# A change to a kernel

A Trainium2 kernel in Tile. Each change is traced through the code before it is run; then its result is given, and at the end why.

## The inputs

From the reference program:

~~~python
D_MODEL = 1024
BATCH = 1
SEQ = 512
DEPTH = 2
GRID_W = 64
CTX_LEN = 256
N_MIXERS = 4
QBLOCK = 128
ROPE_BASE = 10000.0
LN_EPS = 1e-5
RMS_EPS = 1e-6
NEG_INF = -1e30
DEEPNORM_ALPHA = (2.0 * DEPTH) ** 0.25
DEEPNORM_BETA = (8.0 * DEPTH) ** -0.25
MLA_HEADS = 16
MLA_NOPE_DIM = 64
MLA_ROPE_DIM = 32
MLA_V_DIM = 64
MLA_Q_LORA = 384
MLA_KV_LORA = 256
NA_HEADS = 16
NA_HEAD_DIM = 64
NA_ROWS = 8
NA_COLS = 16
NA_QCOLS = 16
NA_KCOLS = 32
DIFF_HEADS = 8
DIFF_HEAD_DIM = 64
SWA_HEADS = 16
SWA_KV_HEADS = 4
SWA_HEAD_DIM = 64
SWA_WINDOW = 128
FFN_HIDDEN = 2816
FFN_CONV = 3
kernel_name = 'hybrid_diffusion_prefix_trunk'
~~~

The reference program's inputs, by name, type and shape:

~~~text
x: float32 [1, 512, 1024]
c: float32 [1, 1024]
ctx: float32 [1, 256, 1024]
c_ctx: float32 [1024]
ada_w: float32 [2, 1024, 6144]
ada_b: float32 [2, 6144]
ln1_g: float32 [2, 1024]
ln1_b: float32 [2, 1024]
ln2_g: float32 [2, 1024]
ln2_b: float32 [2, 1024]
ffn_w_in: float32 [2, 1024, 5632]
ffn_conv_w: float32 [2, 3, 5632]
ffn_conv_b: float32 [2, 5632]
ffn_w_out: float32 [2, 2816, 1024]
mla_w_in: float32 [1, 1024, 672]
mla_q_norm: float32 [1, 384]
mla_kv_norm: float32 [1, 256]
mla_w_qb: float32 [1, 384, 1536]
mla_w_kvb: float32 [1, 256, 2048]
mla_w_o: float32 [1, 1024, 1024]
na_w_qkv: float32 [1, 1024, 3072]
na_rpb: float32 [1, 16, 15, 31]
na_w_o: float32 [1, 1024, 1024]
diff_w_qkv: float32 [0, 1024, 3072]
diff_lambda: float32 [0, 4, 64]
diff_subln: float32 [0, 128]
diff_w_o: float32 [0, 1024, 1024]
swa_w_qkv: float32 [0, 1024, 1536]
swa_sinks: float32 [0, 16]
swa_w_o: float32 [0, 1024, 1024]
~~~

## The kernel

This version passes the check below. Parts that the changes do not touch are left out, as marked.

~~~python
from contextlib import ExitStack
import concourse.bass as bass
import concourse.tile as tile
from concourse import mybir
from concourse.masks import make_identity
from concourse._compat import with_exitstack
F32 = mybir.dt.float32
F32R = mybir.dt.float32r
AF = mybir.ActivationFunctionType
ALU = mybir.AluOpType
AX = mybir.AxisListType
PSUM = bass.MemoryType.PSUM
DRAM = bass.MemoryType.DRAM
D = 1024
S = 512
C = 256
T = S + C
NH = 16
KD = D // 128
FC = 22
ALPHA = 4.0 ** 0.25
LN_EPS = 1e-5
RMS_EPS = 1e-6
MLA_SCALE = 96.0 ** -0.5
NA_SCALE = 64.0 ** -0.5
GEOM = (0, 1, 1, 2)
BAND = (0, 64, 192, 256)
NVK = ((0, 1), (6, 7), (7, 8), (2, 3))
RPB = 15 * 31
PAD = 32
def f(ap):
    return ap.bitcast(F32)
def chunks(ap, k):
    return ap.rearrange("p (k n) -> p k n", k=k)
@with_exitstack
def trunk(ctx, tc, x, cx, cc, ada_w, ada_b, vec, ln1_g, ln1_b, ln2_g, ln2_b, w_in, w_out, m_in, m_qb,
# ... lines 37 to 39 left out
    def pool(name, bufs=1, side=None, space=None):
        kw = {}
        if side:
            kw["side"] = side
        if space is not None:
            kw["space"] = space
        es = ExitStack()
        p = es.enter_context(tc.tile_pool(name=name, bufs=bufs, **kw))
        return p, es.close
# ... lines 49 to 58 left out
    def bank2(name):
        return pp.tile([128, 2, 512], F32, name=name, tag="sc", bufs=2)
    def bank(name, shape, tag="pj"):
        return pp.tile(shape, F32, name=name, tag=tag, bufs=2)
    vt = const.tile([128, vec.shape[1]], F32, name="vt")
    cct = const.tile([128, KD, 2], F32, name="cct")
    nc.sync.dma_start(cct, cc)
    nc.sync.dma_start(vt, vec)
    ident = const.tile([128, 128], F32, name="ident")
    make_identity(nc, ident)
    sil = const.tile([128, KD, 32], F32, name="sil")
    nc.vector.memset(sil, 0.0)
    nc.scalar.activation(sil[:, :, 0:2], cct, AF.Silu)
    mhalf = const.tile([128, 1], F32, name="mhalf")
    nc.vector.memset(mhalf, -0.5)
    fmp = const.tile([128, 2, 3, 2, 16], F32, name="fmp")
    comb = const.tile([128, 3, 2, 2, 8], F32, name="comb")
    QN, KN, LNV, CW, CB = 0, 3, 5, 5 + 64, 5 + 64 + 264
    def lnv(layer, which):
        return vt[:, LNV + (layer * 4 + which) * 8:LNV + (layer * 4 + which) * 8 + 8]
    gates = dram.tile([2, 2, 2, D], F32, name="gates")
    resid = dram.tile([3, T, D], F32, name="resid")
    rp = dram.tile([NH * RPB + 2 * PAD], F32, name="rp")
    zrow = const.tile([1, PAD], F32, name="zrow")
    nc.vector.memset(zrow, 0.0)
    def load(src, n=2048):
        raw = rawp.tile([128, 2048], F32, name="raw", tag="raw", bufs=2)
        last_load[0] = nc.sync.dma_start(raw[:, :n], src).ins
        return raw
    last_load = [None]
    def unit(src, n=2048, p=None, tag="w", bufs=3, eng="p", size=None):
        raw = load(src, n)
        p = p or stream
        hi = p.tile([128, size or 2048], F32R, name=tag + "h", tag=tag + "h", bufs=bufs)
        lo = p.tile([128, size or 2048], F32R, name=tag + "l", tag=tag + "l", bufs=bufs)
        for a in range(0, n, 1024):
            b = min(a + 1024, n)
            nc.scalar.copy(hi[:, a:b], raw[:, a:b])
        for i, a in enumerate(range(0, n, 512)):
            b = min(a + 512, n)
            e = nc.gpsimd if eng == "p" or (eng == "m" and i % 3 == 0) else nc.vector
            e.tensor_tensor(lo[:, a:b], raw[:, a:b], f(hi[:, a:b]), op=ALU.subtract)
        return hi, lo
    def mm3(ps, ah, al, bh, bl, start, stop):
        nc.tensor.matmul(ps, ah, bh, start=start, stop=False)
        nc.tensor.matmul(ps, ah, bl, start=False, stop=False)
        nc.tensor.matmul(ps, al, bh, start=False, stop=stop)
    ada_sb = {}
    def ada_begin(layer, g):
        sb = adap.tile([128, 512], F32, name="adasb", tag="adasb", bufs=1)
        src = bass.AP(tensor=ada_b.tensor, offset=ada_b.offset + (layer * 3 + g) * 2048,
                      ap=[[512, 4], [0, 32], [1, 512]])
        nc.sync.dma_start(sb, src)
        ada_sb[layer, g] = sb
    def ada_rows(layer, g, k0, k1):
        sb = ada_sb[layer, g]
        ps = bank("adaps", [128, 512])
        for k in range(k0, k1):
            raw = load(ada_w[layer, g, k])
            for j in range(4):
                nc.tensor.matmul(ps[32 * j:32 * j + 32, :], sil[:, k, :], raw[:, 512 * j:512 * j + 512],
                                 start=(k == k0), stop=(k == k1 - 1), tile_position=(0, 32 * j),
                                 skip_group_check=True)
        nc.vector.tensor_tensor(sb, ps, sb, op=ALU.add)
# ... lines 123 to 135 left out
    def ada_pieces():
        for layer, g in ((0, 1), (0, 2), (1, 0), (1, 1), (1, 2)):
            for k in range(0, KD, 2):
                def piece(layer=layer, g=g, k=k):
                    if k == 0:
                        ada_begin(layer, g)
                    ada_rows(layer, g, k, k + 2)
                yield piece
            yield lambda layer=layer, g=g: ada_end(layer, g)
    def combine(slot, layer, which, sc, sh):
        for s in range(2):
            a1 = small.tile([128, 8], F32, name="a1", tag="a1")
            nc.vector.tensor_scalar(a1, sc[:, s], 1.0, None, op0=ALU.add)
            nc.vector.tensor_tensor(comb[:, slot, s, 0], lnv(layer, which), a1, op=ALU.mult)
            nc.vector.tensor_tensor(a1, lnv(layer, which + 1), a1, op=ALU.mult)
            nc.vector.tensor_tensor(comb[:, slot, s, 1], a1, sh[:, s], op=ALU.add)
    def bcast(p, src, tag):
        t = p.tile([128, D], F32, name="bc_" + tag, tag=tag, bufs=1)
        nc.sync.dma_start(t, src.to_broadcast([128, D]))
        return t
    opool, close_o = pool("o0", side="left")
    o = opool.tile([128, 8, T], F32, name="o")
    cpool, close_c = pool("c0", side="right")
    cqh = cpool.tile([128, 3, T], F32R, name="cqh")
    cql = cpool.tile([128, 3, T], F32R, name="cql")
    ckh = cpool.tile([128, 2, T], F32R, name="ckh")
    ckl = cpool.tile([128, 2, T], F32R, name="ckl")
    kph = cpool.tile([128, T], F32R, name="kph")
    kpl = cpool.tile([128, T], F32R, name="kpl")
# ... lines 165 to 169 left out
    kct = p0.tile([128, 4, 2, 16], F32, name="kct")
# ... lines 171 to 173 left out
    def load_x(t):
        xt = p0.tile([128, D], F32, name="xt", tag="xt", bufs=2)
        nc.sync.dma_start(xt, x[t * 128:t * 128 + 128] if t < 4 else cx[(t - 4) * 128:(t - 4) * 128 + 128])
        for hf in range(2):
            tr = bank("xtr", [128, 4, 128], "tr")
            for i in range(4):
                k = hf * 4 + i
                nc.tensor.transpose(tr[:, i, :], xt[:, k * 128:k * 128 + 128], ident)
            nc.scalar.copy(xT[:, hf * 4:hf * 4 + 4, t * 128:t * 128 + 128], tr)
    load_x(0)
    load_x(1)
    for c0, c1 in ((0, 3), (3, 6), (6, 8)):
# ... lines 186 to 190 left out
    sc1 = p0.tile([128, 2, 8], F32, name="sc1")
    nc.vector.tensor_scalar(sc1, fmp[:, 0, 0, :, 8:16], 1.0, None, op0=ALU.add)
    sh1 = fmp[:, 0, 0, :, 0:8]
    for t in range(6):
# ... lines 195 to 199 left out
        ah, al = (p0.tile([128, KD, 128], F32R, name="a" + i, tag="a" + i, bufs=3) for i in "hl")
# ... lines 201 to 211 left out
        junk = p0.tile([128, 384], F32, name="junk", tag="junk", bufs=2)
        ss = small.tile([128, 2], F32, name="ss", tag="ss")
# ... lines 214 to 218 left out
        nt = p0.tile([128, 5, 128], F32, name="nt", tag="nt", bufs=2)
        nc.scalar.activation(nt[:, 0:3], pq, AF.Copy, scale=ss[:, 0:1])
        nc.scalar.activation(nt[:, 3:5], pk[:, :256], AF.Copy, scale=ss[:, 1:2])
        ke = p0.tile([128, 4, 32], F32, name="ke", tag="ke", bufs=2)
        if t < 4:
            x1, x2 = pk[:, 256:272], pk[:, 272:288]
            co, si = kct[:, t, 0], kct[:, t, 1]
            kw = p0.tile([128, 4, 16], F32, name="kw", tag="kw", bufs=2)
# ... lines 227 to 230 left out
            for i in range(4):
                nc.gpsimd.tensor_tensor(ke[:, i, 0:16], kw[:, 0], kw[:, 1], op=ALU.subtract)
                nc.gpsimd.tensor_tensor(ke[:, i, 16:32], kw[:, 2], kw[:, 3], op=ALU.add)
        else:
            nc.gpsimd.memset(ke, 0.0)
            nc.vector.tensor_copy(ke[:, 0], pk[:, 256:288])
            nc.vector.tensor_copy(ke[:, 2], pk[:, 256:288])
        t1 = bank("t1", [128, 4, 128], "tr")
        t2 = bank("t2", [128, 4, 128], "tr")
        for i in range(5):
            nc.tensor.transpose((t1 if i < 3 else t2)[:, i % 3, :], nt[:, i], ident)
        nc.tensor.transpose(t2[:, 2, :], ke.rearrange("p a b -> p (a b)"), ident)
        for i in range(5):
# ... lines 244 to 254 left out
    cst = p1.tile([128, 2, S], F32, name="cst")
    nc.sync.dma_start(cst, cs)
    kt = [[[p1.tile([128, T], F32R, name=f"k{par}{b}{n}") for n in "hl"] for par in range(2)] for b in range(2)]
    for b in range(2):
        for par, rows in ((0, slice(64, 128)), (1, slice(0, 64))):
            nc.gpsimd.tensor_copy(kt[b][par][0][rows], f(kph[rows]))
            nc.vector.tensor_copy(kt[b][par][1][rows], f(kpl[rows]))
    vts, qs, es, pts, wkv, wqb, raws = {}, {}, {}, {}, {}, {}, {}
    def w_load(g, which):
        src = m_kvb if which == "k" else m_qb
        for part in range(2 if which == "k" else 3):
            raw = p1.tile([128, 512], F32, name="wr", tag="wr", bufs=3)
            nc.sync.dma_start(raw, src[g, :, part * 512:part * 512 + 512])
            raws[g, which, part] = raw
    def w_split(g, which, part, eng=None):
        n = 1024 if which == "k" else 1536
        if part == 0:
            d = wkv if which == "k" else wqb
            d[g] = [p1.tile([128, n], F32R, name="w" + which + i, tag="w" + which + i, bufs=1) for i in "hl"]
        hi, lo = (wkv if which == "k" else wqb)[g]
        sl = slice(part * 512, part * 512 + 512)
        raw = raws[g, which, part]
        nc.scalar.copy(hi[:, sl], raw)
        (eng or nc.gpsimd).tensor_tensor(lo[:, sl], raw, f(hi[:, sl]), op=ALU.subtract)
    def v_tile(g, t, tag="pj"):
        kvh, kvl = wkv[g]
        tl = slice(t * 128, t * 128 + 128)
        ps = bank("vps", [128, 4, 64], tag)
        for c in range(2):
            b = c * 512 + 256
            mm3(ps, ckh[:, c, tl], ckl[:, c, tl], kvh[:, b:b + 256], kvl[:, b:b + 256], c == 0, c == 1)
        v = p1.tile([128, 4, 128], F32R, name="v", tag="v", bufs=9)
        nc.scalar.copy(v[:, :, 0:64], ps)
        nc.vector.tensor_tensor(v[:, :, 64:128], ps, f(v[:, :, 0:64]), op=ALU.subtract)
        vts[g, t] = v
    def k_part(hp, part, tag="pj"):
        a, n = ((0, 512), (512, 256))[part]
        kvh, kvl = wkv[hp // 2]
        ps = bank("kps", [128, 512], tag)
        for c in range(2):
            b = c * 512 + (hp % 2) * 128
            mm3(ps[:, :n], kvh[:, b:b + 128], kvl[:, b:b + 128], ckh[:, c, a:a + n], ckl[:, c, a:a + n],
                c == 0, c == 1)
        sides = ((0, slice(0, 64)), (1, slice(64, 128)))
        for par, rows in sides:
            nc.scalar.copy(kt[hp % 2][par][0][rows, a:a + n], ps[rows, :n])
# ... lines 301 to 303 left out
    def q_part(h, part, tag="pj"):
        a, n = ((0, 512), (512, 256))[part]
        qwh, qwl = wqb[h // 4]
        if part == 0:
            qs[h] = [p1.tile([128, m], F32R, name=nm, tag=nm, bufs=2)
                     for nm, m in (("rh", S), ("rl", S), ("qh", T), ("ql", T))]
        rh, rl, qh, ql = qs[h]
        ps = bank("qps", [128, 512], tag)
# ... lines 312 to 316 left out
        if part == 0:
            rt = p1.tile([128, S], F32, name="rt", tag="rt", bufs=1)
            nc.vector.tensor_tensor(rt, ps, cst[:, h % 2], op=ALU.mult)
            nc.scalar.copy(rh, rt)
            nc.gpsimd.tensor_tensor(rl, rt, f(rh), op=ALU.subtract)
        nc.vector.scalar_tensor_tensor(ql[:, a:a + n], ps[:, :n], MLA_SCALE, f(qh[:, a:a + n]), op0=ALU.mult,
                                       op1=ALU.subtract)
    def score(h, qg, i):
        rh, rl, qh, ql = qs[h]
        kh, kl = kt[h // 2 % 2][h % 2]
        n = T if qg < 2 else C
        tl = slice(qg * 256 + i * 128, qg * 256 + i * 128 + 128)
        ps = bank2("sc").rearrange("p a b -> p (a b)")
        if qg < 2:
            mm3(ps[:, 0:512], rh[:, tl], rl[:, tl], kh[:, 0:512], kl[:, 0:512], True, True)
        mm3(ps[:, n - 256:n], qh[:, tl], ql[:, tl], kh[:, 512:768], kl[:, 512:768], True, True)
        st = small.tile([128, 4], F32, name="st", tag="st", bufs=8)
        nc.vector.tensor_reduce(st[:, 0:1], ps[:, :n], axis=AX.X, op=ALU.max, negate=True)
        es[h, qg, i] = [p1.tile([128, T], F32, name="e", tag="e", bufs=4), st, ps, n]
    def expo(h, qg, i):
        e, st, ps, n = es[h, qg, i]
        nc.scalar.activation(e[:, :n], ps[:, :n], AF.Exp, bias=st[:, 0:1], scale=1.0, accum_out=st[:, 1:2])
    def unit_sum(h, qg, i):
        e, st, ps, n = es[h, qg, i]
        nc.vector.reciprocal(st[:, 2:3], st[:, 1:2])
        nc.gpsimd.tensor_scalar(e[:, :n], e[:, :n], st[:, 2:3], 1.0, op0=ALU.mult, op1=ALU.mult)
    def tran(h, qg, u):
        tr = bank("ptr", [128, 2, 256], "tr")
        for kk in range(2):
            for i in range(2):
                b = (u * 2 + kk) * 128
                nc.tensor.transpose(tr[:, kk, i * 128:i * 128 + 128], es[h, qg, i][0][:, b:b + 128], ident)
        ph = p1.tile([128, 2, 256], F32R, name="ph", tag="ph", bufs=4)
        pl = p1.tile([128, 2, 256], F32R, name="pl", tag="pl", bufs=4)
        pts[h, qg, u] = ph, pl, tr
    def tran_hi(h, qg, u):
        ph, pl, tr = pts[h, qg, u]
        nc.scalar.copy(ph, tr)
    def tran_lo(h, qg, u):
        ph, pl, tr = pts[h, qg, u]
        nc.vector.tensor_tensor(pl, tr, f(ph), op=ALU.subtract)
    pvs = {}
    def pval(h, qg, u):
        kp = 3 if qg < 2 else 1
        if u == 0:
            pvs[h, qg] = bank("pv", [128, 256], "pj")
        pv = pvs[h, qg]
        ph, pl, _ = pts[h, qg, u]
        for j, pt in ((0, ph), (1, pl)):
            for kk in range(2):
                t = u * 2 + kk if qg < 2 else 4 + kk
                nc.tensor.matmul(pv, vts[h // 4, t][:, h % 4, :], pt[:, kk], start=(u == 0 and j == 0 and kk == 0),
                                 stop=(u == kp - 1 and j == 1 and kk == 1))
    def pout(h, qg):
        pv = pvs[h, qg]
        rows = slice(64 * (h % 2), 64 * (h % 2) + 64)
        other = slice(64 * (1 - h % 2), 64 * (1 - h % 2) + 64)
        ot = p1.tile([128, 256], F32, name="ot", tag="ot", bufs=2)
        nc.scalar.copy(ot[rows], pv[other])
        nc.vector.tensor_tensor(o[rows, h // 2, qg * 256:qg * 256 + 256], pv[rows], ot[rows], op=ALU.add)
    pieces = ada_pieces()
    def ada():
        x_ = next(pieces, None)
        if x_:
            x_()
    def fills(h, qg):
        g, r, n = h // 4, h % 4, h + 1
        end = g == 3
        q0 = lambda: n < NH and q_part(n, 0)
        q1 = lambda: n < NH and q_part(n, 1)
        k0 = lambda: n < NH and k_part(n // 2, 0)
        k1 = lambda: n < NH and k_part(n // 2, 1)
        v = lambda t, gg=g + 1: (lambda: gg < 4 and v_tile(gg, t))
        wl = lambda w: (lambda: end or w_load(g + 1, w))
        ws = lambda w, p: (lambda: end or w_split(g + 1, w, p))
        return {(0, 0): ([v(4, g)], [v(5, g)], [q0]), (0, 1): ([q1], [], [ada]), (0, 2): ([ada], [], [ada]),
                (1, 0): ([q0], [q1], []), (1, 1): ([k0], [k1], [wl("k")]),
                (1, 2): ([ada], [ws("k", 0)], [ws("k", 1)]),
                (2, 0): ([q0], [q1], [wl("q")]), (2, 1): ([ada], [v(0)], [ws("q", 0)]),
                (2, 2): ([v(1), ws("q", 1)], [ada], [ws("q", 2)]),
                (3, 0): ([q0], [q1], []), (3, 1): ([k0], [k1], []), (3, 2): ([ada], [v(2)], [v(3)])}[r, qg]
# ... lines 398 to 412 left out
    def run(items):
        for x_ in items:
            x_()
    order = [(h, qg) for h in range(NH) for qg in range(3)]
    for n, cur in enumerate(order + [None]):
        prev = order[n - 1] if n else None
        un = 0 if prev is None else (3 if prev[1] < 2 else 1)
        f1, f2, f3 = fills(*cur) if cur else ([], [], [])
        if cur:
            score(*cur, 0)
            expo(*cur, 0)
        run(carry)
        carry = []
        run(f1)
        if prev:
            tran(*prev, 0)
# ... lines 429 to 438 left out
        if un > 1:
            tran_lo(*prev, 1)
        run(f2)
        if cur:
            unit_sum(*cur, 1)
# ... lines 444 to 451 left out
        if un > 1:
            carry = [lambda p_=prev: pval(*p_, 2), lambda p_=prev: pout(*p_)]
        elif prev:
            pout(*prev)
# ... lines 456 to 461 left out
    ctx.callback(close_stream)
    for slot, layer, which, pc, ph_ in ((0, 0, 0, 2, 1), (1, 0, 2, 0, 0), (2, 1, 0, 2, 1)):
        src = layer + (slot == 1)
        sc = fmp[:, src, pc, :, 8 * (slot == 1):8 * (slot == 1) + 8]
        sh = fmp[:, src, ph_, :, (0 if slot == 1 else 8):(8 if slot == 1 else 16)]
        combine(slot, layer, which, sc, sh)
    def norm(z):
        st = small.tile([128, 2, 6], F32, name="bn", tag="bn")
        for i in range(2):
            nc.vector.bn_stats(st[:, i], z[:, 512 * i:512 * i + 512])
        mv = small.tile([128, 2], F32, name="mv", tag="mv")
        nc.vector.bn_aggr(mv, st)
        rs = small.tile([128, 1], F32, name="rs", tag="rs")
        nc.vector.tensor_scalar(rs, mv[:, 1:2], LN_EPS, None, op0=ALU.add)
        nc.gpsimd.tensor_tensor(rs, rs, mhalf, op=ALU.pow)
        nc.vector.tensor_scalar(z, z, mv[:, 0:1], rs, op0=ALU.subtract, op1=ALU.mult)
    def to_features(z, t, s, slot, dst, wp):
        dh, dl = dst[s]
        ft = wp.tile([128, D], F32, name="ft", tag="ut1" if slot == 1 else "ft", bufs=2)
        ft = chunks(ft, KD)
        for hf in range(2):
# ... lines 483 to 486 left out
            for i in range(4):
                k = hf * 4 + i
                nc.scalar.activation(ft[:, k], tr[:, i, :], AF.Identity, bias=comb[:, slot, s, 1, k:k + 1],
                                     scale=comb[:, slot, s, 0, k:k + 1])
        if slot == 1 and t < 4:
            src = ft.rearrange("p k (h n) -> p k h n", h=8)
            dh, dl = (w[:, 0].rearrange("p k (h t n) -> p t k h n", h=8, t=4)[:, t] for w in (dh, dl))
        else:
            c0 = (t - 4 * s) * 128
            m = dh.shape[3]
            src, dh, dl = ft, *(w[:, c0 // m, :, c0 % m:c0 % m + 128] for w in (dh, dl))
        nc.scalar.copy(dh, src)
        nc.gpsimd.tensor_tensor(dl, src, f(dh), op=ALU.subtract)
    apool, close_a = pool("ap", side="right")
    ctx.callback(close_a)
    def new_a(slot):
        r = [[apool.tile([128, KD * n], F32R, name=f"a{s}{i}", tag=f"a{s}{i}", bufs=1) for i in "hl"]
             for s, n in (("x", S), ("c", C))]
        return [[w.rearrange("p (s k n) -> p s k n", s=1 if i or slot == 1 else 2, k=KD) for w in p]
                for i, p in enumerate(r)]
    def cols(a, k, c0, n):
        s = int(c0 >= S)
        c0 -= s * S
        m = a[s][0].shape[3]
        if n > m:
            return [w[:, :, k, :] for w in a[s]]
        return [w[:, c0 // m, k, c0 % m:c0 % m + n] for w in a[s]]
    def by_block(eng, dram_rows, t, sb, store):
        for r in range(2):
            ap = bass.AP(tensor=dram_rows.tensor, offset=dram_rows.offset + (t * 128 + r * 8) * D,
                         ap=[[16 * D, 8], [D, 8], [1, D]])
            if store:
                eng.dma_start(ap, sb[64 * r:64 * r + 64])
            else:
                eng.dma_start(sb[64 * r:64 * r + 64], ap)
    def affine(p, g, b):
        eg, eb = bcast(p, g, "eg"), bcast(p, b, "eb")
        nc.gpsimd.tensor_scalar(eg, eg, ALPHA, 1.0, op0=ALU.mult, op1=ALU.mult)
        nc.gpsimd.tensor_scalar(eb, eb, ALPHA, 1.0, op0=ALU.mult, op1=ALU.mult)
        return eg, eb
    def wide(src, xw, eng):
        raw = load(src)
        nc.scalar.copy(xw[0], raw)
        eng.tensor_tensor(xw[1], raw, f(xw[0]), op=ALU.subtract)
        return xw
    def split_rows(o, c0, c1, tl, oh, ol, eng):
        nc.scalar.copy(oh, o[:, c0:c1, tl])
        eng.tensor_tensor(ol, o[:, c0:c1, tl], f(oh), op=ALU.subtract)
        return [(oh[:, c], ol[:, c]) for c in range(c1 - c0)]
    def out_mm(pss, part, us, c):
        wh, wl = us[c // 2]
        for hf in range(2):
            b = (c % 2) * 1024 + hf * 512
            mm3(pss[:, hf], *part, wh[:, b:b + 512], wl[:, b:b + 512], c == 0, c == 7)
    def mixer_out(layer, slot, o, w_o, nt, wl=None, us=None, parts=None, ps0=None):
        wp, close_wp = pool(f"wo{layer}", side="right" if layer else "left")
        wl = wl or wp
        parts = parts or {}
        if us is None:
            xw = wp.tile([128, 2048], F32R, name="xwh"), wp.tile([128, 2048], F32R, name="xwl")
            us = [unit(w_o[u], eng="m") for u in range(3)]
            us.append(wide(w_o[3], xw, nc.vector))
        g1 = [bcast(wl, gates[layer, 0, s:s + 1], f"g1{s}") for s in range(2 if nt > 4 else 1)]
        e1 = affine(wp, ln2_g[0:1], ln2_b[0:1]) if layer else None
        dst = new_a(slot)
        for t in range(nt):
            s = int(t >= 4)
            tl = slice(t * 128, t * 128 + 128)
            xt = wp.tile([128, D], F32, name="xr", tag="xr", bufs=2)
            if layer == 0:
                nc.sync.dma_start(xt, x[t * 128:t * 128 + 128] if t < 4 else cx[(t - 4) * 128:(t - 4) * 128 + 128])
            else:
                by_block(nc.gpsimd, resid[1], t, xt, False)
                nc.vector.tensor_tensor(xt, xt, e1[0], op=ALU.mult)
                nc.gpsimd.tensor_tensor(xt, xt, e1[1], op=ALU.add)
            if t not in parts:
                oh = wl.tile([128, 8, 128], F32R, name="oh", tag="oh", bufs=2)
                ol = wl.tile([128, 8, 128], F32R, name="ol", tag="ol", bufs=2)
                parts[t] = split_rows(o, 0, 8, tl, oh, ol, nc.vector)
            z = wp.tile([128, D], F32, name="z", tag="z", bufs=2)
            pss = ps0 if t == 0 and ps0 is not None else bank2("yps")
            for c in range(8):
                if parts[t][c] is not None:
                    out_mm(pss, parts[t][c], us, c)
            for hf in range(2):
                hs = slice(hf * 512, hf * 512 + 512)
                ps = pss[:, hf]
                nc.vector.tensor_tensor(z[:, hs], ps, g1[s][:, hs], op=ALU.mult)
                if layer == 0:
                    nc.vector.scalar_tensor_tensor(z[:, hs], xt[:, hs], ALPHA, z[:, hs], op0=ALU.mult,
                                                   op1=ALU.add)
                else:
                    nc.vector.tensor_tensor(z[:, hs], xt[:, hs], z[:, hs], op=ALU.add)
            norm(z)
            to_features(z, t, s, slot, dst, wp)
            if layer == 0 and t < 4:
                by_block(nc.sync, resid[0], t, z, True)
            else:
                nc.sync.dma_start(resid[layer * 2, tl], z)
        close_wp()
        return dst
    def ffn(layer, a_in, nt, out_slot, groups):
        n_tok = nt * 128
        wp, close_wp = pool(f"ff{layer}", side="left")
        g2 = [bcast(wp, gates[layer, 1, s:s + 1], f"g2{s}") for s in range(2 if nt > 4 else 1)]
        acc = wp.tile([128, nt, D], F32, name="acc")
        hp, close_hp = pool(f"fh{layer}", side="left")
        hs_, e2 = {}, []
        def up(c):
            wh, wl = unit(w_in[layer, c], eng="m" if c < 3 else "p")
            cw = vt[:, CW + (layer * FC + c) * 6:CW + (layer * FC + c) * 6 + 6]
            cb = vt[:, CB + (layer * FC + c) * 2:CB + (layer * FC + c) * 2 + 2]
            pl = bank2("u")
            segs = [(0, 512, [pl[:, 0], pl[:, 1]])]
            if nt > 4:
                pc = bank("uc", [128, 512])
                segs.append((512, 256, [pc[:, 0:256], pc[:, 256:512]]))
            ut = [(wp if i else hp).tile([128, D if i else n_tok], F32, name=f"ut{i}", tag=f"ut{i}", bufs=2)[:, :n_tok]
                  for i in range(2)]
            for a, n, ps in segs:
                m = 256 if layer and c < 2 else n
                for h0 in range(0, n, m):
                    for i in (1, 0):
                        for k in range(KD):
                            b = k * 256 + i * 128
                            mm3(ps[i][:, h0:h0 + m], wh[:, b:b + 128], wl[:, b:b + 128],
                                *cols(a_in, k, a + h0, m), k == 0, k == KD - 1)
                for i in (1, 0):
# ... lines 615 to 617 left out
                    nc.vector.scalar_tensor_tensor(u[:, 1:], p[:, :n - 1], cw[:, 3 * i:3 * i + 1], u[:, 1:],
                                                   op0=ALU.mult, op1=ALU.add)
                    nc.vector.scalar_tensor_tensor(u[:, :n - 1], p[:, 1:], cw[:, 3 * i + 2:3 * i + 3],
                                                   u[:, :n - 1], op0=ALU.mult, op1=ALU.add)
            nc.scalar.activation(ut[1], ut[1], AF.Silu)
            if layer == 0:
                hm = hp.tile([128, n_tok], F32, name="hm", tag="hm", bufs=1)
# ... lines 625 to 632 left out
            hh = hp.tile([128, n_tok], F32R, name="hh", tag="hh", bufs=4)
            hl = hp.tile([128, n_tok], F32R, name="hl", tag="hl", bufs=4)
            nc.scalar.copy(hh, hm)
            nc.vector.tensor_tensor(hl, hm, f(hh), op=ALU.subtract)
            hs_[c] = hh, hl
        wo = {}
        def fold(t, eg, eb):
            s = int(t >= 4)
            a = acc[:, t]
            rt = wp.tile([128, D], F32, name="rr", tag="rr", bufs=2)
            nc.gpsimd.dma_start(rt, resid[layer * 2, t * 128:t * 128 + 128])
            nc.gpsimd.tensor_tensor(a, a, g2[s], op=ALU.mult)
            nc.vector.tensor_tensor(rt, rt, eg, op=ALU.mult)
            nc.gpsimd.tensor_tensor(a, a, eb, op=ALU.add)
            nc.gpsimd.tensor_tensor(a, a, rt, op=ALU.add)
        def down(gi):
            c0, c1 = groups[gi]
            last = gi == len(groups) - 1
            ws = {}
            for c in range(c0, c1, 2):
                ws[c] = unit(w_out[layer, c // 2])
            if last:
                a2 = new_a(out_slot) if out_slot is not None else None
            for t in range(nt):
                s = int(t >= 4)
                tl = slice(t * 128, t * 128 + 128)
                a = acc[:, t]
                pl = bank2("ops") if last else None
                for hf in range(2):
                    sl = slice(hf * 512, hf * 512 + 512)
                    ps = pl[:, hf] if last else bank("ops", [128, 512], "tr")
                    for c in range(c0, c1):
                        hh, hl = hs_[c]
                        wh, wl = ws[c - (c - c0) % 2]
                        b = ((c - c0) % 2) * 1024 + hf * 512
                        mm3(ps, hh[:, tl], hl[:, tl], wh[:, b:b + 512], wl[:, b:b + 512], c == c0, c == c1 - 1)
                    if gi == 0:
                        nc.scalar.copy(a[:, sl], ps)
                    elif not last:
                        nc.vector.tensor_tensor(a[:, sl], ps, a[:, sl], op=ALU.add)
                    else:
                        nc.vector.tensor_tensor(ps, ps, g2[s][:, sl], op=ALU.mult)
                        nc.vector.tensor_tensor(a[:, sl], ps, a[:, sl], op=ALU.add)
                if last:
                    norm(a)
                    if out_slot is not None:
                        to_features(a, t, s, out_slot, a2, wp)
                        if t < 4:
                            nc.gpsimd.dma_start(resid[1, tl], a)
                    else:
                        nc.vector.tensor_tensor(a, a, e2[0][0], op=ALU.mult)
                        nc.vector.tensor_tensor(a, a, e2[0][1], op=ALU.add)
                        nc.sync.dma_start(out[tl], a)
            if gi == len(groups) - 2:
                e1 = affine(wp, ln1_g[layer:layer + 1], ln1_b[layer:layer + 1])
                for t in range(nt):
                    fold(t, *e1)
                if out_slot is None:
                    e2.append((bcast(wp, ln2_g[layer:layer + 1], "eg"), bcast(wp, ln2_b[layer:layer + 1], "eb")))
            return a2 if last else None
        done = 0
        res = None
        for c in range(FC):
            up(c)
            while done < len(groups) and (groups[done][1] <= c or c == FC - 1):
                res = down(done)
                done += 1
        close_hp()
        keep = pool("vp", side="right") if layer == 0 else None
        close_wp()
        return res, keep
    GR0 = [(i, i + 2) for i in range(0, 18, 2)] + [(18, 22)]
    a2 = mixer_out(0, 0, o, m_o, 6)
    close_o()
    a3, (vp, close_vp) = ffn(0, a2, 6, 1, GR0)
    o1pool, close_o1 = pool("o1", side="left")
    o = o1pool.tile([128, 8, S], F32, name="on")
    p5, close_p5 = pool("p5", side="left")
    p4, close_p4 = pool("p4", side="left")
    nc.sync.dma_start(rp[0:PAD], zrow[0, :])
    nc.sync.dma_start(rp[PAD + NH * RPB:], zrow[0, :])
    nc.sync.dma_start(rp[PAD:PAD + NH * RPB], n_rpb)
    mt = p4.tile([128, 3, 2, 32], F32, name="mt")
    nc.sync.dma_start(mt, msk)
    vb, nw, qsc, kks, qq, bms, sx, px, pvn = {}, {}, {}, {}, {}, {}, {}, {}, {}
    us, parts = [], []
    def n_unit(u):
        if u < 12:
            nw[u] = unit(n_qkv[u], eng="m" if u < 2 else "p")
        elif u < 15:
            us.append(unit(n_o[u - 12]))
        else:
            us.append(wide(n_o[3], [apool.tile([128, KD * C], F32R, name="ac" + i, tag="ac" + i, bufs=1) for i in "hl"],
                           nc.gpsimd))
    def n_part(c0, c1):
        p, tag = (vp, "vn") if c1 <= 4 else (vp, "qs")
        hl = [p.tile([128, 4, 128], F32R, name=tag, tag=tag, bufs=12 if tag == "vn" else 2)[:, :c1 - c0]
              for i in range(2)]
        parts.extend(split_rows(o, c0, c1, slice(0, 128), *hl, nc.gpsimd))
    def n_v(g, t):
        wh, wl = nw[3 * g]
        ps = bank("vps", [128, 4, 64])
        for k in range(KD):
            mm3(ps, *cols(a3, k, t * 128, 128), wh[:, k * 256:k * 256 + 256], wl[:, k * 256:k * 256 + 256],
                k == 0, k == KD - 1)
        v = vp.tile([128, 4, 128], F32R, name="vn", tag="vn", bufs=12)
        nc.scalar.copy(v[:, :, 0:64], ps)
        nc.vector.tensor_tensor(v[:, :, 64:128], ps, f(v[:, :, 0:64]), op=ALU.subtract)
        vb[g, t] = v
    def n_voff(g, i):
        v = vp.tile([128, 4, 128], F32R, name="vn", tag="vn", bufs=12)
        nc.vector.tensor_copy(v[0:64], f(vb[g, i][64:128]))
        nc.scalar.copy(v[64:128], f(vb[g, i + 1][0:64]))
        vb[g, 6 + i] = v
    def n_q(p):
        wh, wl = nw[3 * (p // 2) + 1 + p % 2]
        ps = bank("qp", [128, 512])
        for k in range(KD):
            mm3(ps, wh[:, k * 256:k * 256 + 128], wl[:, k * 256:k * 256 + 128], *cols(a3, k, 0, S),
                k == 0, k == KD - 1)
        q = vp.tile([128, 512], F32, name="qs", tag="qs", bufs=2)
        nc.scalar.activation(q, ps, AF.Copy, scale=NA_SCALE)
        qsc[p] = q
    def n_k(p, part):
        a, n = ((0, 512), (512, 256))[part]
        wh, wl = nw[3 * (p // 2) + 1 + p % 2]
        if part == 0:
            kks[p] = [p4.tile([128, T], F32R, name=f"kk{i}", tag=f"kk{i}", bufs=2) for i in range(2)]
        ps = bank("kp", [128, 512])
        for k in range(KD):
            b = k * 256 + 128
            mm3(ps[:, :n], wh[:, b:b + 128], wl[:, b:b + 128], *cols(a3, k, a, n), k == 0, k == KD - 1)
        for i in range(2):
            me = slice(64 * i, 64 * i + 64)
            nc.scalar.copy(kks[p][i][me, a:a + n], ps[me, :n])
        for i in range(2):
            me, ot = slice(64 * i, 64 * i + 64), slice(64 - 64 * i, 128 - 64 * i)
            nc.vector.tensor_tensor(kks[p][i][ot, a:a + n], ps[me, :n], f(kks[p][i][me, a:a + n]),
                                    op=ALU.subtract)
    def n_build(h):
        i = h % 2
        me, ot = slice(64 * i, 64 * i + 64), slice(64 - 64 * i, 128 - 64 * i)
        q1 = p4.tile([128, 512], F32R, name=f"q1{i}", tag=f"q1{i}", bufs=1)
        q2 = p4.tile([128, 512], F32R, name=f"q2{i}", tag=f"q2{i}", bufs=1)
        q = qsc[h // 2]
        nc.scalar.copy(q1[me], q[me])
        nc.scalar.copy(q1[ot], q[me])
        nc.vector.tensor_tensor(q2[me], q[me], f(q1[me]), op=ALU.subtract)
        nc.vector.tensor_copy(q2[ot], f(q2[me]))
        qq[h] = q1, q2
    def n_bias(h):
        br = p4.tile([128, 272], F32, name="br", tag="br", bufs=2)
        for hb in range(2):
            src = bass.AP(tensor=rp.tensor, offset=rp.offset + PAD + (h + 1) * RPB - 7 * 31 - 265 + 1 + 8 * hb,
                          ap=[[31, 8], [1, 8], [1, 265]])
            nc.sync.dma_start(br[64 * hb:64 * hb + 64, 0:265], src)
        bms[h] = []
        for gm in range(3):
            bm = p4.tile([128, 256], F32, name=f"bm{gm}", tag=f"bm{gm}", bufs=2 if gm == 1 else 1)
            w = br[:, 248 + 8 * gm:]
            src = bass.AP(tensor=w.tensor, offset=w.offset, ap=[w.ap[0], [-8, 4], [-31, 8], [-1, 8]])
            dst = bm.rearrange("p (a m c) -> p a m c", a=4, m=8)
            mv = [mt[:, gm, i].rearrange("p (a c) -> p a c", a=4).unsqueeze(2).to_broadcast([128, 4, 8, 8])
                  for i in range(2)]
            nc.gpsimd.tensor_tensor(dst, src, mv[0], op=ALU.mult)
            nc.gpsimd.tensor_tensor(dst, dst, mv[1], op=ALU.add)
            bms[h].append(bm)
    def n_score(h, jj):
        q1, q2 = qq[h]
        kk = kks[h // 2][h % 2]
        ps = bank2("scn")
        st = small.tile([128, 12], F32, name="sn", tag="sn", bufs=4)
        for i in range(2):
            j = 2 * jj + i
            qa, qb = q1[:, j * 128:j * 128 + 128], q2[:, j * 128:j * 128 + 128]
            for c0, rhs in ((256, kk[:, 512:768]), (0, kk[:, BAND[j]:BAND[j] + 256])):
                nc.tensor.matmul(ps[:, i, c0:c0 + 256], qa, rhs, start=True, stop=False)
                nc.tensor.matmul(ps[:, i, c0:c0 + 256], qb, rhs, start=False, stop=True)
            nc.vector.tensor_reduce(st[:, i:i + 1], ps[:, i, 256:512], axis=AX.X, op=ALU.max)
            nc.vector.tensor_tensor_reduce(ps[:, i, 0:256], ps[:, i, 0:256], bms[h][GEOM[j]], 1.0, st[:, i:i + 1],
                                           ALU.add, ALU.max, st[:, 2 + i:3 + i])
            nc.vector.tensor_scalar(st[:, 4 + i:5 + i], st[:, 2 + i:3 + i], -1.0, None, op0=ALU.mult)
        es_ = []
        for i in range(2):
            e = p5.tile([128, 512], F32, name="en", tag="en", bufs=4)
            nc.scalar.activation(e, ps[:, i], AF.Exp, bias=st[:, 4 + i:5 + i], scale=1.0, accum_out=st[:, 6 + i:7 + i])
            es_.append(e)
        for i in range(2):
            nc.vector.reciprocal(st[:, 8 + i:9 + i], st[:, 6 + i:7 + i])
            nc.gpsimd.tensor_scalar(es_[i], es_[i], st[:, 8 + i:9 + i], 1.0, op0=ALU.mult, op1=ALU.mult)
        sx[h, jj] = es_
    def n_tran(h, jj, i):
        tr = bank("trn", [128, 4, 128], "tr")
        for c in range(4):
            nc.tensor.transpose(tr[:, c, :], sx[h, jj][i][:, c * 128:c * 128 + 128], ident)
        pt = p5.tile([128, 4, 2, 128], F32R, name="pt", tag="pt", bufs=2)
        nc.scalar.copy(pt[:, :, 0], tr)
        nc.vector.tensor_tensor(pt[:, :, 1], tr, f(pt[:, :, 0]), op=ALU.subtract)
        px[h, jj, i] = pt
    def n_pv(h, jj, i):
        if i == 0:
            pvn[h, jj] = bank("pvn", [128, 2, 256])
        keys = NVK[2 * jj + i] + (4, 5)
        for c in range(4):
            nc.tensor.matmul(pvn[h, jj][:, i, :], vb[h // 4, keys[c]][:, h % 4, :], px[h, jj, i][:, c],
                             start=(c == 0), stop=(c == 3))
    def n_out(h, jj):
        pv = pvn[h, jj]
        rows = slice(64 * (h % 2), 64 * (h % 2) + 64)
        other = slice(64 - 64 * (h % 2), 128 - 64 * (h % 2))
        ot = p5.tile([128, 2, 256], F32, name="otn", tag="otn", bufs=1)
        nc.scalar.copy(ot[rows], pv[other])
        nc.vector.tensor_tensor(ot[rows], pv[rows], ot[rows], op=ALU.add)
        dst = o[rows, h // 2, :].rearrange("p (r b c) -> p b r c", r=8, b=8)
        for j in range(2):
            jb = 2 * (2 * jj + j)
            nc.gpsimd.tensor_tensor(dst[:, jb:jb + 2],
                                    ot[rows, j, 0:128].rearrange("p (b r c) -> p b r c", b=2, r=8),
                                    ot[rows, j, 128:256].rearrange("p (b r c) -> p b r c", b=2, r=8),
                                    op=ALU.add)
    n_unit(0)
    n_unit(1)
    for t in range(4):
        n_v(0, t)
    n_q(0)
    n_k(0, 0)
    n_k(0, 1)
    n_bias(0)
    n_unit(2)
    n_build(0)
    steps = [(h, jj) for h in range(NH) for jj in range(2)]
    for n, cur in enumerate(steps + [None]):
        prev = steps[n - 1] if n else None
        f1, f2 = [], []
        if cur:
            h, jj = cur
            g, r, p = h // 4, h % 4, h // 2 + 1
            if jj == 0:
                if h + 1 < NH:
                    f2.append(lambda h=h: n_bias(h + 1))
            else:
                if h + 1 < NH:
                    f2.append(lambda h=h: n_build(h + 1))
            if r == 0 and jj == 0:
                f1 += [lambda g=g: n_v(g, 4), lambda g=g: n_v(g, 5)]
                f2 += [lambda g=g, i=i: n_voff(g, i) for i in range(3)]
            if p < 8:
                if r % 2 == 0 and jj == 0:
                    f1.append(lambda p=p: n_q(p))
                if r % 2 == 0 and jj == 1:
                    f1.append(lambda p=p: n_k(p, 0))
                if r % 2 == 1 and jj == 0:
                    f1.append(lambda p=p: n_k(p, 1))
            if r >= 2 and g < 3:
                f2.append(lambda g=g, t=2 * (r - 2) + jj: n_v(g + 1, t))
            if (r, jj) in ((0, 1), (1, 0), (2, 0)):
                f2.append(lambda u=3 * g + 3 + r: n_unit(u))
            if (h, jj) == (14, 0):
                f2.append(lambda: n_part(0, 4))
            if (h, jj) == (14, 1):
                f2.append(lambda: n_unit(15))
            if (h, jj) == (15, 0):
                f2.append(lambda: n_part(4, 7))
            n_score(*cur)
        else:
            close_p4()
            ps0 = bank2("yps")
            for c in range(4):
                out_mm(ps0, parts[c], us, c)
            f1 += [lambda c=c: out_mm(ps0, parts[c], us, c) for c in range(4, 7)]
        if prev:
            n_tran(*prev, 0)
            n_tran(*prev, 1)
        run(f1)
        if prev:
            n_pv(*prev, 0)
            n_pv(*prev, 1)
            n_out(*prev)
        run(f2)
    tap("on", o)
    wl, close_wl = pool("wl", side="left")
    oh, ol = (wl.tile([128, 1, 128], F32R, name="p7" + i) for i in "hl")
    last = split_rows(o, 7, 8, slice(0, 128), oh, ol, nc.vector)
    close_vp()
    a4 = mixer_out(1, 2, o, n_o, 4, wl, us, {0: [None] * 7 + last}, ps0)
    close_wl()
    close_p5()
    close_o1()
    ffn(1, a4, 4, None, GR0)
def layout(i):
    import numpy as np
    g = lambda n: np.asarray(i[n])
    con = np.ascontiguousarray
    col = lambda v: v.reshape(-1, 128).T
    r = {}
    r["x"] = con(g("x").reshape(S, D))
    r["cx"] = con(g("ctx").reshape(C, D))
    r["cc"] = con(np.stack([g("c").reshape(KD, 128).T, g("c_ctx").reshape(KD, 128).T], -1))
    r["ada_w"] = con(g("ada_w").reshape(2, KD, 128, 3, 2048).transpose(0, 3, 1, 2, 4))
    r["ada_b"] = con(g("ada_b"))
    v = [col(g("mla_q_norm")[0]), col(g("mla_kv_norm")[0])]
    for l in range(2):
        v += [col(g(n)[l]) for n in ("ln1_g", "ln1_b", "ln2_g", "ln2_b")]
    for l in range(2):
        v.append(g("ffn_conv_w")[l].reshape(3, 2, FC, 128).transpose(3, 2, 1, 0).reshape(128, -1))
    for l in range(2):
        v.append(g("ffn_conv_b")[l].reshape(2, FC, 128).transpose(2, 1, 0).reshape(128, -1))
    r["vec"] = con(np.concatenate(v, 1))
    for n in ("ln1_g", "ln1_b", "ln2_g", "ln2_b"):
# ... lines 942 to 954 left out
    w = g("na_w_qkv")[0].reshape(KD, 128, 3, D)
    us = []
    for u in range(4):
        us.append(w[:, :, 2, 256 * u:256 * u + 256])
        for p in (2 * u, 2 * u + 1):
            us.append(np.concatenate([w[:, :, 0, 128 * p:128 * p + 128], w[:, :, 1, 128 * p:128 * p + 128]], -1))
    r["n_qkv"] = con(np.stack(us).transpose(0, 2, 1, 3)).reshape(12, 128, 2048)
    r["n_rpb"] = con(g("na_rpb").reshape(NH, RPB)[:, ::-1]).reshape(-1)
    r["n_o"] = con(g("na_w_o")[0].reshape(4, 2, 128, D).transpose(0, 2, 1, 3)).reshape(4, 128, 2048)
    t = np.arange(S)
    inv = np.float32(10000.0) ** (-np.arange(8, dtype=np.float32) / 8)
# ... lines 966 to 983 left out
ORDER = ["x", "cx", "cc", "ada_w", "ada_b", "vec", "ln1_g", "ln1_b", "ln2_g", "ln2_b", "w_in", "w_out", "m_in",
         "m_qb", "m_kvb", "m_o", "n_qkv", "n_rpb", "n_o", "cs", "kcs", "msk"]
def kernel(**inputs):
    import numpy as np
# ... lines 988 to 991 left out
    args = [nc.dram_tensor(n, arrays[n].shape, mybir.dt.from_np(arrays[n].dtype), kind="ExternalInput").ap()
            for n in ORDER]
    out = nc.dram_tensor("out", (S, D), F32, kind="ExternalOutput").ap()
    with tile.TileContext(nc, schedule_with_timeline_sim=True) as tc:
        trunk(tc, *args, out)
    r = run_bass_kernel_spmd(nc, [{n: arrays[n] for n in ORDER}], core_ids=[0])
    return np.asarray(r.results[0]["out"]).reshape(1, S, D)
~~~

## The check

Each version is built for the chip and then run in the instruction-level simulator with its race detector on. The run must end, and the outputs must be finite and agree with the reference within bounds. A version can fail by a data race, a semaphore race, a deadlock, NaN or inf, wrong values, a read of memory that it has not written, or a refusal by the build. The simulator fills memory that was never written with NaN and refuses most reads of bytes that still belong to an earlier tile. Tile gives a tile its slot at its first write; tiles of one tag take their slots in the order in which the code first writes them, while other ready work may be reordered; a deadlock over slots is found when the kernel is built.

## Change 1, to the kernel above

~~~diff
--- before.py
+++ after.py
@@ -538,7 +538,7 @@
         for hf in range(2):
             b = (c % 2) * 1024 + hf * 512
             mm3(pss[:, hf], *part, wh[:, b:b + 512], wl[:, b:b + 512], c == 0, c == 7)
-    def mixer_out(layer, slot, o, w_o, nt, wl=None, us=None, parts=None, ps0=None):
+    def mixer_out(layer, slot, o, w_o, nt, wl=None, us=None, parts=None, ps=None):
         wp, close_wp = pool(f"wo{layer}", side="right" if layer else "left")
         wl = wl or wp
         parts = parts or {}
@@ -564,7 +564,7 @@
                 ol = wl.tile([128, 8, 128], F32R, name="ol", tag="ol", bufs=2)
                 parts[t] = split_rows(o, 0, 8, tl, oh, ol, nc.vector)
             z = wp.tile([128, D], F32, name="z", tag="z", bufs=2)
-            pss = ps0 if t == 0 and ps0 is not None else bank2("yps")
+            pss = ps[t] if ps and t in ps else bank2("yps")
             for c in range(8):
                 if parts[t][c] is not None:
                     out_mm(pss, parts[t][c], us, c)
@@ -715,7 +715,7 @@
     mt = p4.tile([128, 3, 2, 32], F32, name="mt")
     nc.sync.dma_start(mt, msk)
     vb, nw, qsc, kks, qq, bms, sx, px, pvn = {}, {}, {}, {}, {}, {}, {}, {}, {}
-    us, parts = [], []
+    us, parts, ends = [], {0: [], 1: []}, []
     def n_unit(u):
         if u < 12:
             nw[u] = unit(n_qkv[u], eng="m" if u < 2 else "p")
@@ -724,23 +724,23 @@
         else:
             us.append(wide(n_o[3], [apool.tile([128, KD * C], F32R, name="ac" + i, tag="ac" + i, bufs=1) for i in "hl"],
                            nc.gpsimd))
-    def n_part(c0, c1):
+    def n_part(t, c0, c1):
         p, tag = (vp, "vn") if c1 <= 4 else (vp, "qs")
-        hl = [p.tile([128, 4, 128], F32R, name=tag, tag=tag, bufs=12 if tag == "vn" else 2)[:, :c1 - c0]
+        hl = [p.tile([128, 4, 128], F32R, name=tag, tag=tag, bufs=13 if tag == "vn" else 2)[:, :c1 - c0]
               for i in range(2)]
-        parts.extend(split_rows(o, c0, c1, slice(0, 128), *hl, nc.gpsimd))
+        parts[t] += split_rows(o, c0, c1, slice(t * 128, t * 128 + 128), *hl, nc.gpsimd)
     def n_v(g, t):
         wh, wl = nw[3 * g]
         ps = bank("vps", [128, 4, 64])
         for k in range(KD):
             mm3(ps, *cols(a3, k, t * 128, 128), wh[:, k * 256:k * 256 + 256], wl[:, k * 256:k * 256 + 256],
                 k == 0, k == KD - 1)
-        v = vp.tile([128, 4, 128], F32R, name="vn", tag="vn", bufs=12)
+        v = vp.tile([128, 4, 128], F32R, name="vn", tag="vn", bufs=13)
         nc.scalar.copy(v[:, :, 0:64], ps)
         nc.vector.tensor_tensor(v[:, :, 64:128], ps, f(v[:, :, 0:64]), op=ALU.subtract)
         vb[g, t] = v
     def n_voff(g, i):
-        v = vp.tile([128, 4, 128], F32R, name="vn", tag="vn", bufs=12)
+        v = vp.tile([128, 4, 128], F32R, name="vn", tag="vn", bufs=13)
         nc.vector.tensor_copy(v[0:64], f(vb[g, i][64:128]))
         nc.scalar.copy(v[64:128], f(vb[g, i + 1][0:64]))
         vb[g, 6 + i] = v
@@ -781,7 +781,7 @@
         nc.vector.tensor_copy(q2[ot], f(q2[me]))
         qq[h] = q1, q2
     def n_bias(h):
-        br = p4.tile([128, 272], F32, name="br", tag="br", bufs=2)
+        br = p4.tile([128, 272], F32, name="br", tag="br", bufs=1)
         for hb in range(2):
             src = bass.AP(tensor=rp.tensor, offset=rp.offset + PAD + (h + 1) * RPB - 7 * 31 - 265 + 1 + 8 * hb,
                           ap=[[31, 8], [1, 8], [1, 265]])
@@ -846,10 +846,10 @@
         dst = o[rows, h // 2, :].rearrange("p (r b c) -> p b r c", r=8, b=8)
         for j in range(2):
             jb = 2 * (2 * jj + j)
-            nc.gpsimd.tensor_tensor(dst[:, jb:jb + 2],
+            ends[:] = [nc.gpsimd.tensor_tensor(dst[:, jb:jb + 2],
                                     ot[rows, j, 0:128].rearrange("p (b r c) -> p b r c", b=2, r=8),
                                     ot[rows, j, 128:256].rearrange("p (b r c) -> p b r c", b=2, r=8),
-                                    op=ALU.add)
+                                    op=ALU.add).ins]
     n_unit(0)
     n_unit(1)
     for t in range(4):
@@ -888,18 +888,20 @@
             if (r, jj) in ((0, 1), (1, 0), (2, 0)):
                 f2.append(lambda u=3 * g + 3 + r: n_unit(u))
             if (h, jj) == (14, 0):
-                f2.append(lambda: n_part(0, 4))
+                f2.append(lambda: n_part(0, 0, 4))
             if (h, jj) == (14, 1):
                 f2.append(lambda: n_unit(15))
             if (h, jj) == (15, 0):
-                f2.append(lambda: n_part(4, 7))
+                f2.append(lambda: n_part(0, 4, 7))
+                f2.append(lambda: n_part(1, 0, 4))
             n_score(*cur)
         else:
             close_p4()
-            ps0 = bank2("yps")
+            pss = {t: bank2("yps") for t in range(2)}
             for c in range(4):
-                out_mm(ps0, parts[c], us, c)
-            f1 += [lambda c=c: out_mm(ps0, parts[c], us, c) for c in range(4, 7)]
+                out_mm(pss[0], parts[0][c], us, c)
+            f1 += [lambda t=t, c=c: out_mm(pss[t], parts[t][c], us, c) for t, c0, c1 in ((0, 4, 7), (1, 0, 4))
+                   for c in range(c0, c1)]
         if prev:
             n_tran(*prev, 0)
             n_tran(*prev, 1)
@@ -911,10 +913,15 @@
         run(f2)
     tap("on", o)
     wl, close_wl = pool("wl", side="left")
-    oh, ol = (wl.tile([128, 1, 128], F32R, name="p7" + i) for i in "hl")
-    last = split_rows(o, 7, 8, slice(0, 128), oh, ol, nc.vector)
+    for t in range(2):
+        c0 = len(parts[t])
+        hl = [wl.tile([128, 8 if t else 1, 128], F32R, name="o" + i, tag=f"o{i}" if t else f"p{i}", bufs=t + 1)
+              for i in "hl"]
+        hl = [w[:, :8 - c0] for w in hl]
+        parts[t] = [None] * c0 + split_rows(o, c0, 8, slice(t * 128, t * 128 + 128), *hl, nc.vector)
     close_vp()
-    a4 = mixer_out(1, 2, o, n_o, 4, wl, us, {0: [None] * 7 + last}, ps0)
+    with tc.issue_after(ends[0]):
+        a4 = mixer_out(1, 2, o, n_o, 4, wl, us, parts, pss)
     close_wl()
     close_p5()
     close_o1()
~~~

### Trace

1. The diff, hunk by hunk.
 - `mixer_out` signature: parameter `ps0=None` becomes `ps=None`, now a map from token tile to PSUM tile.
 - `pss = ps[t] if ps and t in ps else bank2("yps")`: chooses a tile of tag "sc" (2 slots of 2 banks).
 - `parts` becomes `{0: [], 1: []}`; `ends` is a new list.
 - `n_part(t, c0, c1)`: "vn" bufs 12 to 13, rows `t*128`, appends to `parts[t]`.
 - `n_v`, `n_voff`: "vn" bufs 13.
 - `n_bias`: "br" bufs 2 to 1.
 - `n_out`: keeps the last gpsimd add's `.ins` in `ends`.
 - Steps: `n_part(1, 0, 4)` added at (15, 0); two "yps" tiles at the end; chunks 0 to 3 of tile 1 are multiplied in `f1`.
 - Tail: the remaining chunks are split into `wl` tiles; `mixer_out` runs under `tc.issue_after(ends[0])`.

2. Slots of "vn". Each tile is 4*128*4 = 2048 bytes. Group 3 keeps v 0..5 and three offset tiles, so 9. `n_part(0, 0, 4)` at (14, 0) takes 2, making 11; `n_part(1, 0, 4)` at (15, 0) takes 2, making 13. The group 3 tiles are read until the last `n_pv`, and the part tiles until the final matmuls. 13 slots hold them all, so no tile waits on a later one. The pool grows 2048 bytes while "br" gives back 1088 before padding; the total cannot be formed from the printed lines.

3. Does one "br" slot deadlock? `n_bias(h)` loads by two DMAs and the gpsimd multiplies read it within the same call. `n_bias(h+1)`'s first DMA waits on those earlier reads. It costs overlap only.

4. Slots of "qs". `n_part(0, 4, 7)` takes two; the earlier holders are `qsc[6]` and `qsc[7]`, last read by `n_build(13)` and `n_build(15)`, the latter run in `f2` of (14, 1). Both reads precede (15, 0). The new call for tile 1 has c1 = 4, so it goes to "vn" and adds nothing here.

5. Does `n_part(1, 0, 4)` read finished data? It reads `o[:, 0:4, 128:256]`, i.e. heads 0 to 7, whose `n_out` calls come long before (15, 0). Tail: c0 = 7 for t = 0 and 4 for t = 1, read after `n_out` of (15, 1). `[None]*7 + 1` and `[None]*4 + 4` both have length 8. These reads have their writers.

6. PSUM at the end. The two "yps" tiles take the slots of the scores of (15, 0) and (15, 1), whose exponentials precede in code. Tile 0 gets its first write at the `out_mm` before `f1`, tile 1 in `f1`, matching the order of creation. Each half of a "yps" tile is one 2 KiB bank, so the open groups of tiles 0 and 1 are in different banks, and one's first matmul does not clear the other's written bits (the Trainium skill's PSUM page: such a matmul clears its own bank in the quadrants it writes). Tile 1's group is left open after chunk 3: `start` only at c == 0, `stop` at c == 7. Its completion depends on `mixer_out` selecting the same tile.

7. `wl` tags. For t = 1 the tag is "oh"/"ol" with bufs 2 and shape [128, 8, 128], matching what `mixer_out` uses for t = 2, 3. For t = 0 "ph"/"pl" are 512 bytes each, in place of the old `p7` pair. Sound.

8. `issue_after`: the target is the last gpsimd add of `n_out`, traced before every instruction in the block. Edges from later gpsimd work to it run with program order, so they form no cycle.

9. Does `mixer_out` select the right tile on each trip? The name `ps` is now the parameter. Lower in the same loop, unchanged by the diff, stands
 `ps = pss[:, hf]`
 inside `for hf in range(2)`. This is the same function scope, so it rebinds the parameter. Formerly the parameter was `ps0`, which nothing rebinds.

10. First call, layer 0, `ps=None`. t = 0: `ps` is None, `bank2` is called. After the hf loop `ps` is the view `pss[:, 1]`, [128, 512]. t = 1: `ps and t in ps` is asked of a view, not a map. The membership test of an integer on an access pattern is either unsupported, or falls back to indexing row after row until an error past row 127; unless that is exactly the error that ends a Python iteration, it propagates. This occurs while the kernel is traced, at the second trip of the first `mixer_out`, before any later code is built. If a comparison were instead true, `ps[1]` would be one partition row, and `pss[:, hf]` would no longer have the needed shape.

11. Suppose the test quietly gave False. Layer 0 would then be right, with a fresh tile each trip. Layer 1, t = 0: `ps` is the map, `ps[0]` is right. Then `ps` is rebound to `pss[:, 1]`. t = 1: a new "yps" tile is taken, and `parts[1]` holds None for chunks 0 to 3, so the first matmul is chunk 4 with `c == 0` False. No matmul with the start flag reaches this tile. By the same PSUM page it adds to the old bank contents where bits are set and overwrites elsewhere. Chunks 0 to 3 are lost with the abandoned `pss[1]`. Rows 128 to 255 could not come out right.

12. Weighing. Slots, banks, `o` reads and the ordering edge close. The shadowed `ps` is certain on every schedule, since it is Python control flow at trace time. It is met first in layer 0 at t = 1, where a PSUM view is used as a map; the likeliest outcome is an exception that stops the build. Should that test pass silently, layer 1's second tile fails by wrong values or by a read of another tile's bytes. The forecast is a refused build, with wrong values as the second possibility.

Verdict before the run: the build refuses it (chance of passing: 3 in 100).

### Result

The version read memory that it had not written, or went out of bounds.

~~~text
RuntimeError: Attempt to read data for psum tensor yps_13748 (id: 754) accessed memory that's potentially conflicting with
  - yps_13571 (line 60, id: 748)
~~~

## Trying a fix

Steps 9 and 11 found it. `yps_13748` (id 754) is the fresh tile that layer 1 takes at t = 1; its first matmul, chunk 4 without `start`, reads bytes still held for `yps_13571` (id 748, `bank2` at line 60), likely one of the two prepared tiles.

~~~diff
--- before.py
+++ after.py
@@ -539,5 +539,5 @@
             b = (c % 2) * 1024 + hf * 512
             mm3(pss[:, hf], *part, wh[:, b:b + 512], wl[:, b:b + 512], c == 0, c == 7)
-    def mixer_out(layer, slot, o, w_o, nt, wl=None, us=None, parts=None, ps=None):
+    def mixer_out(layer, slot, o, w_o, nt, wl=None, us=None, parts=None, begun=None):
         wp, close_wp = pool(f"wo{layer}", side="right" if layer else "left")
         wl = wl or wp
@@ -565,5 +565,5 @@
                 parts[t] = split_rows(o, 0, 8, tl, oh, ol, nc.vector)
             z = wp.tile([128, D], F32, name="z", tag="z", bufs=2)
-            pss = ps[t] if ps and t in ps else bank2("yps")
+            pss = begun[t] if begun and t in begun else bank2("yps")
             for c in range(8):
                 if parts[t][c] is not None:
~~~

Nothing rebinds `begun`, so layer 1 finds both prepared tiles; at t = 1 chunks 4 to 7 join the group that chunk 0 started. Trips 2 and 3 take fresh tiles whose chunk 0 carries `start`. Both "sc" slots stay held until the first two trips drain them, and the code asks for no third tile before that. The build already accepted the space and the `issue_after` edges; the remaining risk is a hidden ordering fault between the pools at the tail. Chance of passing: 88 in 100.

The patched version passed the check.

The pass confirms that the rebound name was the fault: with `begun` left alone, layer 1 finishes both prepared tiles. The patch cures it and gives up nothing of the change; the printed code shows no other place to mend. It does not prove the single slot of "br", the 13 of "vn" or `issue_after` one by one, nor which prepared tile the message meant, and the patched version was not run on a chip.

## Why change 1 failed

The Trainium skill's PSUM page gives the rule: a matmul without the start flag adds where the written bit is set and overwrites where it is clear. Before the change nothing rebound `ps0`, so the continued group kept the tile that chunk 0 had started. What a chip would compute depends on the slot that the fresh tile takes. In the slot of the prepared tile 0, chunks 4 to 7 meet the sum of tile 0 and chunks 0 to 3 of tile 1 are missing. In the slot of the prepared tile 1, which nothing uses after chunk 3, those banks still hold the sum of chunks 0 to 3 with the written bits set, and chunks 4 to 7 could complete it by accident. Nothing in the code promises that slot, so the version is wrong to rely on it. The failing version was not run on a chip.

The trace in hindsight. Step 9 found the rebinding and step 11 followed it to the actual failure. Step 10 went wrong in ranking an exception at trace time first: nothing printed shows how a view answers a membership test, and the run reached the simulator's refusal in layer 1, so the condition `ps and t in ps` evidently came out false on the trips after the rebinding, in both layers. Step 12 kept that ranking. Once the test is taken as false, the stated check on bytes of an earlier tile puts its refusal ahead of wrong values. Step 11 also said too much in calling chunks 0 to 3 lost and rows 128 to 255 certain to be wrong: that holds if the fresh tile takes the slot of tile 0, but not necessarily if it takes the slot of the abandoned tile 1.

To carry over. When a change renames a parameter, search the whole function for assignments to the new name, and carry the loop to its second trip; an accumulation that continues in a fresh PSUM tile without a start matmul adds to that bank's old bytes wherever the written bit is set.
